# A change to a kernel

A Trainium2 kernel in raw Bass for eight cores. Each change is traced through the code before it is run; then its result is given, and at the end why.

## The reference

~~~python
import functools
import jax, jax.numpy as jnp
from jax import lax
import numpy as np
D_MODEL = 2048
BATCH = 4
SEQ = 2048
DEPTH = 1
DEC_BATCH = 128
DEC_SEQ = 8
PAST_LEN = 16384
PAGE_SIZE = 128
ATTN_WIDTH = D_MODEL // 2
CONV_CH = D_MODEL - ATTN_WIDTH
HEAD_DIM = 64
N_HEADS = ATTN_WIDTH // HEAD_DIM
N_KV_HEADS = max(1, N_HEADS // 4)
GROUP = N_HEADS // N_KV_HEADS
KV_WIDTH = N_KV_HEADS * HEAD_DIM
WINDOW = 128
BLOCK = 128
CONV_K = 3
D_FF = ((8 * D_MODEL // 3 + 255) // 256) * 256
IN_WIDTH = ATTN_WIDTH + 2 * KV_WIDTH + 3 * CONV_CH
SPLITS = [ATTN_WIDTH, ATTN_WIDTH + KV_WIDTH, ATTN_WIDTH + 2 * KV_WIDTH,
          ATTN_WIDTH + 2 * KV_WIDTH + CONV_CH, ATTN_WIDTH + 2 * KV_WIDTH + 2 * CONV_CH]
EPS = 1e-6
NEG = -1e30
kernel_name = "hymba_swa_sink_shortconv_convffn_step"
def _rmsnorm(x, g):
    xf = x.astype(jnp.float32)
    y = xf * lax.rsqrt(jnp.mean(xf * xf, axis=-1, keepdims=True) + EPS) * g.astype(jnp.float32)
    return y.astype(x.dtype)
def _alibi_slopes():
    h = jnp.arange(1, N_HEADS + 1, dtype=jnp.float32)
    return jnp.exp2(-8.0 * h / N_HEADS).reshape(N_KV_HEADS, GROUP)
def _sink_attend(q, k, v, dist, valid, sinks):
    s = jnp.einsum('...qkgd,...skd->...kgqs', q, k,
                   preferred_element_type=jnp.float32) * (HEAD_DIM ** -0.5)
    slopes = _alibi_slopes()[:, :, None, None]
    s = jnp.where(valid, s - slopes * dist, NEG)
    sink = sinks.astype(jnp.float32).reshape(N_KV_HEADS, GROUP)[:, :, None]
    m = jnp.maximum(jnp.max(s, axis=-1), sink)
    p = jnp.exp(s - m[..., None])
    denom = jnp.sum(p, axis=-1) + jnp.exp(sink - m)
    w = (p / denom[..., None]).astype(v.dtype)
    return jnp.einsum('...kgqs,...skd->...qkgd', w, v)
def _attend_prompt(q, k, v, sinks):
    b, t = q.shape[:2]
    nb = t // BLOCK
    qb = q.reshape(b, nb, BLOCK, N_KV_HEADS, GROUP, HEAD_DIM)
    def with_prev(a):
        a = a.reshape(b, nb, BLOCK, N_KV_HEADS, HEAD_DIM)
        prev = jnp.concatenate([jnp.zeros_like(a[:, :1]), a[:, :-1]], axis=1)
        return jnp.concatenate([prev, a], axis=2)
    qi = jnp.arange(BLOCK)[:, None]
    kj = jnp.arange(2 * BLOCK)[None, :]
    dist = qi - kj + BLOCK
    key_pos = jnp.arange(nb)[:, None, None] * BLOCK + kj[None] - BLOCK
    valid = (dist >= 0) & (dist <= WINDOW) & (key_pos >= 0)
    out = _sink_attend(qb, with_prev(k), with_prev(v), dist.astype(jnp.float32),
                       valid[:, None, None], sinks)
    return out.reshape(b, t, ATTN_WIDTH)
def _attend_sample(q, k, v, sinks, k_buf, v_buf):
    b, t = q.shape[:2]
    kk = jnp.concatenate([k_buf.astype(k.dtype), k], axis=1)
    vv = jnp.concatenate([v_buf.astype(v.dtype), v], axis=1)
    qi = jnp.arange(t)[:, None]
    kj = jnp.arange(WINDOW + t)[None, :]
    dist = qi + WINDOW - kj
    valid = (dist >= 0) & (dist <= WINDOW)
    out = _sink_attend(q.reshape(b, t, N_KV_HEADS, GROUP, HEAD_DIM), kk, vv,
                       dist.astype(jnp.float32), valid, sinks)
    return out.reshape(b, t, ATTN_WIDTH)
def _causal_dwconv(u, prev, w):
    t = u.shape[1]
    ext = jnp.concatenate([prev.astype(u.dtype), u], axis=1)
    out = w[0] * ext[:, 0:t]
    for j in range(1, CONV_K):
        out = out + w[j] * ext[:, j:j + t]
    return out, ext[:, t:]
def _layer(x, attend_fn, conv_prev, ffn_prev, g_attn_norm, w_in, attn_sinks, conv_w,
           g_out_attn, g_out_conv, w_out, g_ffn_norm, w_gate, w_up, ffn_conv_w, ffn_conv_b, w_down):
    b, t, _ = x.shape
    h = _rmsnorm(x, g_attn_norm)
    q, k, v, gate_b, gate_c, u_in = jnp.split(h @ w_in, SPLITS, axis=-1)
    k = k.reshape(b, t, N_KV_HEADS, HEAD_DIM)
    v = v.reshape(b, t, N_KV_HEADS, HEAD_DIM)
    attn = attend_fn(q, k, v, attn_sinks)
    conv_out, conv_state = _causal_dwconv(gate_c * u_in, conv_prev, conv_w)
    sconv = gate_b * conv_out
    mixed = jnp.concatenate([_rmsnorm(attn, g_out_attn), _rmsnorm(sconv, g_out_conv)], axis=-1)
    x = x + mixed @ w_out
    h = _rmsnorm(x, g_ffn_norm)
    a, ffn_state = _causal_dwconv(h @ w_gate, ffn_prev, ffn_conv_w)
    x = x + (jax.nn.silu(a + ffn_conv_b) * (h @ w_up)) @ w_down
    return x, k, v, conv_state, ffn_state
def setup_inputs(seed: int = 0) -> dict:
    key = jax.random.key(seed)
    ks = jax.random.split(key, 24)
    f32 = jnp.float32
    nrm = lambda k, shape, s=1.0: (jax.random.normal(k, shape, f32) * s).astype(f32)
    gain = lambda k, shape: 1.0 + 0.02 * jax.random.normal(k, shape, f32)
    return {
        "x_prompt": nrm(ks[0], (BATCH, SEQ, D_MODEL)),
        "x_sample": nrm(ks[1], (DEC_BATCH, DEC_SEQ, D_MODEL)),
        "cache_k_window": nrm(ks[2], (DEPTH, DEC_BATCH, WINDOW, N_KV_HEADS, HEAD_DIM)),
        "cache_v_window": nrm(ks[3], (DEPTH, DEC_BATCH, WINDOW, N_KV_HEADS, HEAD_DIM)),
        "state_conv": nrm(ks[4], (DEPTH, DEC_BATCH, CONV_K - 1, CONV_CH)),
        "state_ffn_conv": nrm(ks[5], (DEPTH, DEC_BATCH, CONV_K - 1, D_FF)),
        "g_attn_norm": gain(ks[6], (DEPTH, D_MODEL)),
        "w_in": nrm(ks[7], (DEPTH, D_MODEL, IN_WIDTH), D_MODEL ** -0.5),
        "attn_sinks": nrm(ks[8], (DEPTH, N_HEADS), 0.5),
        "conv_w": nrm(ks[9], (DEPTH, CONV_K, CONV_CH), CONV_K ** -0.5),
        "g_out_attn": gain(ks[10], (DEPTH, ATTN_WIDTH)),
        "g_out_conv": gain(ks[11], (DEPTH, CONV_CH)),
        "w_out": nrm(ks[12], (DEPTH, D_MODEL, D_MODEL), D_MODEL ** -0.5),
        "g_ffn_norm": gain(ks[13], (DEPTH, D_MODEL)),
        "w_gate": nrm(ks[14], (DEPTH, D_MODEL, D_FF), D_MODEL ** -0.5),
        "w_up": nrm(ks[15], (DEPTH, D_MODEL, D_FF), D_MODEL ** -0.5),
        "ffn_conv_w": nrm(ks[16], (DEPTH, CONV_K, D_FF), CONV_K ** -0.5),
        "ffn_conv_b": nrm(ks[17], (DEPTH, D_FF), 0.01),
        "w_down": nrm(ks[18], (DEPTH, D_FF, D_MODEL), D_FF ** -0.5),
        "g_final": gain(ks[19], (D_MODEL,)),
    }
def reference(x_prompt, x_sample, cache_k_window, cache_v_window, state_conv, state_ffn_conv,
              g_attn_norm, w_in, attn_sinks, conv_w, g_out_attn, g_out_conv, w_out,
              g_ffn_norm, w_gate, w_up, ffn_conv_w, ffn_conv_b, w_down, g_final):
    yp, ys = x_prompt, x_sample
    bp = x_prompt.shape[0]
    kwp, vwp, cvp, ffp = [], [], [], []
    kws, vws, cvs, ffs = [], [], [], []
    for l in range(DEPTH):
        w = (g_attn_norm[l], w_in[l], attn_sinks[l], conv_w[l], g_out_attn[l], g_out_conv[l],
             w_out[l], g_ffn_norm[l], w_gate[l], w_up[l], ffn_conv_w[l], ffn_conv_b[l], w_down[l])
        conv0 = jnp.zeros((bp, CONV_K - 1, CONV_CH), yp.dtype)
        ffn0 = jnp.zeros((bp, CONV_K - 1, D_FF), yp.dtype)
        yp, kp, vp, cp, fp = _layer(yp, _attend_prompt, conv0, ffn0, *w)
        kwp.append(kp[:, -WINDOW:])
        vwp.append(vp[:, -WINDOW:])
        cvp.append(cp)
        ffp.append(fp)
        att_s = functools.partial(_attend_sample, k_buf=cache_k_window[l], v_buf=cache_v_window[l])
        ys, k_s, v_s, c_s, f_s = _layer(ys, att_s, state_conv[l], state_ffn_conv[l], *w)
        kws.append(jnp.concatenate([cache_k_window[l].astype(k_s.dtype), k_s], axis=1)[:, -WINDOW:])
        vws.append(jnp.concatenate([cache_v_window[l].astype(v_s.dtype), v_s], axis=1)[:, -WINDOW:])
        cvs.append(c_s)
        ffs.append(f_s)
    y_prompt = _rmsnorm(yp, g_final)
    y_sample = _rmsnorm(ys, g_final)
    return (y_prompt, y_sample,
            jnp.stack(kwp), jnp.stack(vwp), jnp.stack(cvp), jnp.stack(ffp),
            jnp.stack(kws), jnp.stack(vws), jnp.stack(cvs), jnp.stack(ffs))
~~~

## The kernel

This version passes the check below. Parts that the changes do not touch are left out, as marked.

~~~python
import numpy as np
from contextlib import ExitStack
import concourse.bass as bass
import concourse.mybir as mybir
from concourse.bass_utils import run_bass_kernel_spmd
F32 = mybir.dt.float32
BF16 = mybir.dt.bfloat16
F16 = mybir.dt.float16
ALU = mybir.AluOpType
AF = mybir.ActivationFunctionType
AX = mybir.AxisListType
_ESZ = {F32: 4, BF16: 2, F16: 2}
# ... lines 13 to 16 left out
NC = 1154
# ... lines 18 to 21 left out
    __slots__ = ("eng", "fn", "deps", "dmadeps", "sig", "semval", "dma", "dsem", "dval", "prev_same_sem", "vc")
class Tracker:
# ... lines 24 to 38 left out
    def regions(self, ap):
# ... lines 40 to 47 left out
        ps, pn = pat[0]
# ... lines 49 to 58 left out
        while len(dims) > 1:
            st, cnt = dims[0]
# ... lines 61 to 65 left out
        ext = sum((c - 1) * abs(s) for s, c in dims)
        return [(name, p0, p0 + pn, s * esz, (s + ext + 1) * esz) for s in starts]
    def add(self, eng, fn, reads, writes, dma=None):
        op = _Op()
        op.eng = eng
# ... lines 71 to 86 left out
        for (name, p0, p1, b0, b1) in rregs:
# ... lines 88 to 91 left out
        for (name, p0, p1, b0, b1) in wregs:
# ... lines 93 to 102 left out
        for (name, p0, p1, b0, b1) in rregs:
# ... lines 104 to 149 left out
    def emit(self):
# ... lines 151 to 156 left out
        def wait(eng, sem, val):
            key = (eng, id(sem))
# ... lines 159 to 162 left out
        for op in self.ops:
            eng = op.eng
            need = []
            for e, j in op.deps.items():
                need.append((self.csem[e], self.ops[j].semval))
            for j in op.dmadeps:
                p = self.ops[j]
                need.append((p.dsem, p.dval))
            if op.dma is not None and op.prev_same_sem is not None:
                p = self.ops[op.prev_same_sem]
                need.append((p.dsem, p.dval))
# ... lines 174 to 192 left out
    def dma(self, q, out, in_, after=(), wr=()):
        eo = self.eobj[q]
        return self.add(q, lambda: eo.dma_start(out=out, in_=in_), [in_, *after], [out, *wr], dma=q)
    def mm(self, out, lhsT, rhs, start=True, stop=True, skip=False):
        nc = self.nc
        kw = {"skip_group_check": True} if skip else {}
        return self.add("pe", lambda: nc.tensor.matmul(out, lhsT, rhs, start=start, stop=stop, **kw), [lhsT, rhs], [out])
# ... lines 200 to 202 left out
    def act(self, out, in_, func, bias=None, scale=1.0, accum_out=None):
        nc = self.nc
        kw = {}
        rd = [in_]
        if bias is not None:
            kw["bias"] = bias
            if not isinstance(bias, (int, float)):
                rd.append(bias)
        if not isinstance(scale, (int, float)):
            rd.append(scale)
        kw["scale"] = scale
        wr = [out]
        if accum_out is not None:
            kw["accum_out"] = accum_out
            wr.append(accum_out)
        return self.add("act", lambda: nc.scalar.activation(out=out, in_=in_, func=func, **kw), rd, wr)
    def tt(self, eng, out, in0, in1, op):
        eo = self.eobj[eng]
        return self.add(eng, lambda: eo.tensor_tensor(out=out, in0=in0, in1=in1, op=op), [in0, in1], [out])
    def ts(self, eng, out, in0, s1, s2, op0, op1=None):
# ... lines 223 to 232 left out
    def stt(self, eng, out, in0, scalar, in1, op0, op1):
        eo = self.eobj[eng]
        rd = [in0, in1]
        if not isinstance(scalar, (int, float)):
            rd.append(scalar)
        return self.add(eng, lambda: eo.scalar_tensor_tensor(out=out, in0=in0, scalar=scalar, in1=in1, op0=op0, op1=op1), rd, [out])
    def copy(self, eng, out, in_):
        if eng == "act":
            nc = self.nc
            return self.add("act", lambda: nc.scalar.copy(out=out, in_=in_), [in_], [out])
        eo = self.eobj[eng]
        return self.add(eng, lambda: eo.tensor_copy(out=out, in_=in_), [in_], [out])
# ... lines 245 to 253 left out
V_GA, V_GF, V_GOC, V_CW, V_FW, V_FB, V_GN, V_N = 0, 16, 32, 40, 64, 196, 240, 256
# ... lines 255 to 266 left out
C_GA = C_SH + 16
# ... lines 268 to 271 left out
O_ONE = 1024
# ... lines 273 to 278 left out
O_Z = O_P + 74864
assert O_BC + 2688 <= O_WR and O_C + 9472 <= O_WR
TY = [(0, 258), (258, 514), (514, 770), (770, 1026), (1026, 1282)]
VT = [(0, 2)] + [(2 + 128 * i, 130 + 128 * i) for i in range(9)] + [(1154, 1282)]
# ... lines 283 to 296 left out
DSL = ((("U", 0), ("C", 0)), (("B", 0), ("U", 1)), (("Q", 4), ("Q", 5)), (("C", 1), ("B", 1)), (("Q", 6), ("Q", 7)),
# ... lines 298 to 300 left out
def build_nc(same_engine_sync=True):
    nc = bass.Bass("TRN2", target_bir_lowering=False)
    with ExitStack() as es:
        T = Tracker(nc, es, same_engine_sync=same_engine_sync)
# ... lines 305 to 325 left out
        x2_d = nc.dram_tensor("x2s", [16, 128, NC], F32).ap()
# ... lines 327 to 341 left out
        psall = es.enter_context(nc.psum_tensor("psb", [128, 4096], F32))
        psb = [psall[:, 512 * i:512 * i + 512] for i in range(8)]
        def V(off, shape, dt=F32):
            n = 1
            for s in shape:
                n *= s
            nb = n * _ESZ[dt]
            assert off % 4 == 0 and nb % 4 == 0 and off + nb <= ARENA_BYTES, (off, shape)
            a = arena[:, off // 4:(off + nb) // 4]
            if dt != F32:
                a = a.bitcast(dt)
            if len(shape) == 2:
                a = a.rearrange("p (a b) -> p a b", a=shape[0])
            elif len(shape) == 3:
                a = a.rearrange("p (a b c) -> p a b c", a=shape[0], b=shape[1])
            elif len(shape) == 4:
                a = a.rearrange("p (a b c d) -> p a b c d", a=shape[0], b=shape[1], c=shape[2])
            return a
# ... lines 360 to 367 left out
        onesf = V(O_ONE, [128])
# ... lines 369 to 371 left out
        def col(o):
            return cfv(o, 1)
# ... lines 374 to 405 left out
        mixedT = V(O_Z, [16, NC], F16)
        assert O_H2 == O_Z + 36928
        O_E = O_H2
        accB = V(O_H2 + 8192, [NC])
# ... lines 410 to 414 left out
        aS = V(O_H2 + 52696, [128])
# ... lines 416 to 431 left out
        def wput(i, dst, src, after=()):
# ... lines 433 to 454 left out
        def h_in(t, q):
            a, b = TY[t]
            W = b - a
# ... lines 458 to 469 left out
        def ssum(t, q):
            W = TY[t][1] - TY[t][0]
            T.mm(psb[7][:, 0:W], onesf, sqx[q % 2][:, 0, 0:W], start=(q == 0), stop=(q == 3))
        def rstd1(t):
            W = TY[t][1] - TY[t][0]
# ... lines 475 to 512 left out
        def v_ps(i, bk):
            c0, c1 = VT[i]
            o = 0 if i < 3 else 256 * ((i + 1) % 2)
            return psb[bk[i if i < 3 else 0]][0:c1 - c0, o:o + 256]
        def vq(t, q, bk):
            for i in v_tiles(t):
                c0, c1 = VT[i]
                for k in range(4 * q, 4 * q + 4):
                    T.mm(v_ps(i, bk), hT[:, k, c0:c1], wk(1, k, 0, 256), start=(k == 0), stop=(k == 15), skip=True)
        def v_post(t, bk):
            for i in v_tiles(t):
                c0, c1 = VT[i]
# ... lines 525 to 529 left out
        def v_task(t):
            bk = [rb()]
            for i in v_tiles(t):
                c0, c1 = VT[i]
# ... lines 534 to 536 left out
        def q_mm(qc, t, si, bank, k0=0, k1=16):
# ... lines 538 to 552 left out
        def osum(t, o_):
            W = OW[t]
# ... lines 555 to 557 left out
        def osums(t, n0=0, n1=4):
# ... lines 559 to 639 left out
        T.copy("dve", identh, ident)
        T.tt("dve", ST, ST, cfv(C_SK, 16), ALU.add)
        T.act(ST, ST, AF.Exp)
        T.tt("dve", SH, cfv(C_SH, 16), cfv(C_SK, 16), ALU.add)
        T.act(SH, SH, AF.Exp)
        T.tt("dve", STs.rearrange("p (c t) -> p c t", c=8), STs.rearrange("p (c t) -> p c t", c=8),
             bc_mid(cfv(C_SF, 8), 8), ALU.add)
        T.act(STs, STs, AF.Exp)
        T.dma("sp", goab, goa_d.partition_broadcast(128))
        abank = {"i": 0}
        def ab2():
            b = 4 + 2 * (abank["i"] % 2)
            abank["i"] += 1
            return b
        def load_cache(pr):
            T.dma("pool", KTs, ckt_d[pr].rearrange("p (a b) -> p a b", a=16))
            T.dma("pool", Vc.rearrange("p a b -> p (a b)"), cvt_d[pr])
        def att_S(pr, G, g):
            b0 = ab2()
            for op in range(2):
                for bl in range(2):
                    n = 2 * G + bl + 1
                    q0 = 2 + 128 * (n - 1)
                    k0 = 130 + 128 * (n - 1) - 128 * op
                    for half in range(2):
                        pb = 64 * half
                        T.mm(psb[b0 + half][:, (op * 2 + bl) * 128:(op * 2 + bl + 1) * 128],
                             KT[pb:pb + 64, pr, k0:k0 + 128], mixedT[pb:pb + 64, 4 * pr + g, q0 - 0:q0 + 128])
            def exps():
                for half in range(2):
                    h = 8 * pr + 4 * half + g
                    for op in range(2):
                        T.act(Ef_(half, g)[:, op * 256:op * 256 + 256],
                              psb[b0 + half][:, op * 256:op * 256 + 256], AF.Exp,
                              bias=col((C_BO if op == 0 else C_BP) + h), scale=0.125)
            def masks():
                m = cb[:, B_MF:B_MF + 512] if G == 0 else cb[:, B_M:B_M + 512]
                for half in range(2):
                    T.tt("dve", Ef_(half, g), Ef_(half, g), m, ALU.mult)
            return exps, masks
        def Ef_(half, g):
            return V(O_E + (half * 4 + g) * 1024, [512], BF16)
        ai = {"i": 0}
        def att_PV(pr, G, bl):
            n = 2 * G + bl + 1
            b0 = ab2()
            for g in range(4):
                for half in range(2):
                    j = 2 * pr + half
                    for op in range(2):
                        oo = psb[b0 + half][:, g * 65:g * 65 + 65]
                        lt = Ef_(half, g)[:, (op * 2 + bl) * 128:(op * 2 + bl + 1) * 128]
                        vt = n + 1 - op
                        T.mm(oo, lt, vtm[:, vt, j * 65:(j + 1) * 65], start=(op == 0), stop=(op == 1), skip=True)
            i_ = ai["i"] % 2
            ai["i"] += 1
            c0 = 2 + 128 * (n - 1)
            A_ = mixedT[:, 4 * pr:4 * pr + 4, c0:c0 + 128]
            def fin():
                for half in range(2):
                    dn = den[:, i_ * 8 + half * 4:i_ * 8 + half * 4 + 4]
                    v = psb[b0 + half][:, 0:260].rearrange("p (g d) -> p g d", g=4)
                    T.tt("dve", dn, v[:, :, 64], ST[:, 8 * pr + 4 * half:8 * pr + 4 * half + 4], ALU.add)
                    T.recip(dn, dn)
                    T.tt("dve", A_[:, :, 64 * half:64 * half + 64], v[:, :, 0:64], bc_mid(dn, 64), ALU.mult)
                T.act(junk.rearrange("p (g d) -> p g d", g=4), A_, AF.Square, accum_out=ssqA[:, n, pr:pr + 1])
            return fin
# ... lines 707 to 712 stand in the diff
            if n == 0:
                T.stt("dve", Abf[pr][0:2], Ah[pr][0:2], rAc[0:2, 0:1], goab[0:2, pr * 512:(pr + 1) * 512], ALU.mult, ALU.mult)
            else:
                c0 = 2 + 128 * (n - 1)
                T.stt("dve", Abf[pr].rearrange("p (g d) -> p g d", g=4), mixedT[:, 4 * pr:4 * pr + 4, c0:c0 + 128], rAc[:, n:n + 1],
                      goab[:, pr * 512:(pr + 1) * 512].rearrange("p (g d) -> p g d", g=4), ALU.mult, ALU.mult)
        def trans(n, pr):
            pt = psb[ab2()].bitcast(F16)
            m, c0 = (2, 0) if n == 0 else (128, 2 + 128 * (n - 1))
            for g in range(4):
                T.tr(pt[:, g * m:(g + 1) * m], Abf[pr][0:m, g * 128:(g + 1) * 128], identh[0:m, 0:m])
            T.copy("act", mixedT[:, pr * 4:pr * 4 + 4, c0:c0 + m], pt[:, 0:4 * m].rearrange("p (g t) -> p g t", g=4))
        def halo_S(pr):
            b0 = ab2()
            for half in range(2):
                pb = 64 * half
                T.mm(psb[b0 + half][:, 0:8], KT[pb:pb + 64, pr, 2:130], mixedT[pb:pb + 64, 4 * pr:4 * pr + 4, 0:2])
                T.mm(psb[b0 + half][0:2, 8:16], KT[pb:pb + 64, pr, 0:2], mixedT[pb:pb + 64, 4 * pr:4 * pr + 4, 0:2])
            def soft():
                for half in range(2):
# ... lines 733 to 738 stand in the diff
        def halo_PV(pr):
            b0 = ab2()
            for g in range(4):
                for half in range(2):
                    j = 2 * pr + half
                    s = slice(half * 8 + g * 2, half * 8 + g * 2 + 2)
                    oo = psb[b0 + half][0:2, g * 65:g * 65 + 65]
                    T.mm(oo, EhO[:, s], vtm[:, 1, j * 65:(j + 1) * 65], start=True, stop=False, skip=True)
                    T.mm(oo, EhP[0:2, s], vtm[0:2, 0, j * 65:(j + 1) * 65], start=False, stop=True, skip=True)
# ... lines 748 to 750 left out
            def fin():
                for half in range(2):
                    dn = den[0:2, i_ * 8 + half * 4:i_ * 8 + half * 4 + 4]
                    v = psb[b0 + half][0:2, 0:260].rearrange("p (g d) -> p g d", g=4)
                    T.tt("dve", dn, v[:, :, 64], SH[0:2, 8 * pr + 4 * half:8 * pr + 4 * half + 4], ALU.add)
                    T.recip(dn, dn)
                    T.tt("dve", A3[0:2, :, half, :], v[:, :, 0:64], bc_mid(dn, 64), ALU.mult)
                T.act(junk[0:2], Ah[pr][0:2], AF.Square, accum_out=ssqA[0:2, 0, pr:pr + 1])
            return fin
        Ec = [V(O_E + i * 1024, [16, 4, 8], BF16) for i in range(2)]
        En = [V(O_E + 2048 + i * 1024, [16, 4, 8], BF16) for i in range(2)]
        sS = V(O_E + 4096, [512])
        sqS = V(O_E + 6144, [512])
        def samp_S(pr, half):
            b0 = ab2()
            pb = 64 * half
            pc, pn = psb[b0], psb[b0 + 1]
            for s in range(16):
                T.mm(pc[:, s * 32:(s + 1) * 32], KTs[pb:pb + 64, s, :],
                     mixedT[pb:pb + 64, 4 * pr:4 * pr + 4, 1026 + 8 * s:1034 + 8 * s])
            T.mm(pn[:, :], KT[pb:pb + 64, pr, 1154:1282], mixedT[pb:pb + 64, 4 * pr:4 * pr + 4, 1026:1154])
            def soft():
# ... lines 773 to 783 stand in the diff
            return soft
        def samp_PV(pr):
            b0 = ab2()
            X, Y = psb[b0], psb[b0 + 1]
            for half in range(2):
                pb = 64 * half
                j = 2 * pr + half
                en = En[half].rearrange("p a b c -> p (a b c)")
                ec = Ec[half].rearrange("p a b c -> p (a b c)")
                T.mm(X[pb:pb + 64, :], vtm[:, 10, j * 65:j * 65 + 64], en, start=True, stop=False, skip=True)
                for s in range(16):
                    T.mm(X[pb:pb + 64, s * 32:(s + 1) * 32], Vc[:, s, pb:pb + 64], ec[:, s * 32:(s + 1) * 32],
                         start=False, stop=(s == 15), skip=True)
                T.mm(Y[pb:pb + 64, :], onesb, en, start=True, stop=False, skip=True)
                T.mm(Y[pb:pb + 64, :], onesb, ec, start=False, stop=True, skip=True)
            F, R = Af[0], Af[1]
# ... lines 800 to 808 stand in the diff
                          scale=col(C_GA + pr * 4 + g))
                T.act(sqS, F, AF.Square)
                sq4 = sqS.rearrange("p (s g t) -> p s g t", s=16, g=4)
                aV = aS.rearrange("p (s t) -> p s t", s=16)
# ... lines 813 to 816 left out
                    T.tt("pool", aV, aV, sq4[:, :, 1, :], ALU.add)
                T.tt("pool", aV, aV, sq4[:, :, 2, :], ALU.add)
                T.tt("pool", aV, aV, sq4[:, :, 3, :], ALU.add)
            return fin
# ... lines 821 to 828 stand in the diff
        PROD = (("P1", 0, 0), ("P2", 1, 2), ("P6", 0, 5), ("P5", 2, 1), ("P7", 0, 4), ("P3", 2, 3), ("P4", 0, 6))
        def wop(s, name, k):
# ... lines 831 to 838 left out
        def dmm(s, u, p):
            name, bi, q = PROD[p]
            W = OW[u]
# ... lines 842 to 855 left out
        def ub(c):
            return V(CB[UB[c]], [1188])
        def cbuf(c):
            return V(CB[CBf[c]], [1188])
        def bb(c):
            return V(CB[BB[c]], [1156])
        def x16(ap):
            return ap.rearrange("p (s t) -> p s t", s=16)
        def evict(s, u, p):
            name, bi, q = PROD[p]
            W = OW[u]
            ps = psb[bank(s, u, bi)][:, 0:W]
            sa, sb = [x[:, 0:W] for x in tE[u]]
            def put(ci, h, tmp):
                kind, c = DSL[s][ci]
# ... lines 871 to 879 left out
                for o_, sl, g_ in parts:
                    i0, i1 = ps[:, sl], None if tmp is None else tmp[:, sl]
                    if g_:
                        i0 = x16(i0)
                        i1 = None if i1 is None else x16(i1)
                    if tmp is None:
                        T.copy("act", o_, i0)
                    else:
                        T.tt("dve", o_, i0, i1, ALU.add)
            if name in ("P1", "P5"):
                T.copy("act", sa, ps)
            elif name == "P6":
                T.copy("act", sb, ps)
# ... lines 893 to 895 left out
                put(1, 1, sa)
            elif name == "P3":
# ... lines 898 to 904 stand in the diff
            return x16(buf[:, 1028:1188])
        def conv(c):
            U, C = ub(c), cbuf(c)
            L = 1186
            def mulu():
                T.tt("dve", C[:, 0:1028], C[:, 0:1028], U[:, 0:1028], ALU.mult)
                T.tt("dve", ext(C)[:, :, 2:10], ext(C)[:, :, 2:10], x16(U[:, 1028:1156]), ALU.mult)
                T.copy("act", ext(C)[:, :, 0:2], scT[:, c, :].rearrange("p (s r) -> p s r", s=16))
            def tap0():
                T.act(U[:, 0:L], C[:, 0:L], AF.Copy, scale=col(V_CW + c))
                kept(c)
            def tap(j):
                T.stt("dve", U[:, 0:L], C[:, j:j + L], col(V_CW + 8 * j + c), U[:, 0:L], ALU.mult, ALU.add)
            return [mulu, tap0, lambda: tap(1), lambda: tap(2)]
        def kept(c):
            C = cbuf(c)
            T.copy("pool", cuk[:, c, 0:2], C[:, 1026:1028])
            T.copy("pool", cuk[:, c, 2:34].rearrange("p (s r) -> p s r", s=16), ext(C)[:, :, 8:10])
# ... lines 923 to 954 stand in the diff
        def later(n, f):
            queue.append([clock["n"] + n, f])
        def run_due():
            for it in [x for x in queue if x[0] <= clock["n"]]:
                queue.remove(it)
                it[1]()
# ... lines 961 to 968 stand in the diff
                return
            if kind == "S":
                ex, mk = att_S(*st[2:])
                ex()
                later(2, mk)
            elif kind == "PV":
                later(1, att_PV(*st[2:]))
# ... lines 976 to 990 stand in the diff
                later(1, samp_PV(st[2]))
# ... lines 992 to 998 stand in the diff
                EV.setdefault((s, q + n), []).append(f)
        where = {kc: s for s in range(NS) for kc in DSL[s]}
        for s in range(NS - 2):
            for q, n in ((8, 0), (9, 1), (10, 2), (12, 3)):
                at(s, q, lambda s=s, n=n: wsum(5 + s, n))
# ... lines 1004 to 1016 stand in the diff
            if s == 0:
                at(s, 0, lambda: load_cache(0))
# ... lines 1019 to 1025 stand in the diff
            while apos["i"] < len(att) and apos["w"] < AW * frac:
                apos["w"] += att[apos["i"]][0]
                step(att[apos["i"]])
                apos["i"] += 1
        last = []
        for s in range(NS - 2):
# ... lines 1032 to 1040 stand in the diff
        assert apos["i"] == len(att)
        def pair(b, W):
            return psall[:, b * 512:b * 512 + 1024].rearrange("p (h c) -> p h c", h=2)[:, :, 0:W]
        def conv7(u):
            U, C = ub(7), cbuf(7)
            c0, c1 = ((0, 578), (578, 1186))[u]
            def mulu():
                if u == 0:
                    T.tt("dve", C[:, 0:580], C[:, 0:580], U[:, 0:580], ALU.mult)
                else:
                    T.tt("dve", C[:, 580:1028], C[:, 580:1028], U[:, 580:1028], ALU.mult)
                    T.tt("dve", ext(C)[:, :, 2:10], ext(C)[:, :, 2:10], x16(U[:, 1028:1156]), ALU.mult)
                    T.copy("act", ext(C)[:, :, 0:2], scT[:, 7, :].rearrange("p (s r) -> p s r", s=16))
            def tap0():
                T.act(U[:, c0:c1], C[:, c0:c1], AF.Copy, scale=col(V_CW + 7))
                if u == 1:
                    kept(7)
# ... lines 1058 to 1076 stand in the diff
            for h in range(2):
                c = c0 + h * W
                T.mm(psb[2 * u + h][:, 0:W], onesf, accB[:, c:c + W], start=True, stop=False)
                T.mm(psb[2 * u + h][:, 0:W], onesf, bb(7)[:, c + 2:c + 2 + W], start=False, stop=True)
            ln = V(O_H2 + 48056, [2, 290])[:, :, 0:W]
            T.act(ln, pair(2 * u, W), AF.Ln, bias=epsc, scale=1.0 / 1024)
# ... lines 1083 to 1090 stand in the diff
        XE = [O_H2 + 5880, O_H2 + 12808, O_P + 63200, O_P + 51328] + [O_H2 + 28432 + i * RWB for i in range(3)]
        XM = [O_P + 12288 + i * RWB for i in range(5)]
# ... lines 1093 to 1118 left out
        def wo_mm(i, h, k0, k1):
            oc, t = ROWS[i]
            a = TA[t][h]
            W = TW[t]
# ... lines 1123 to 1127 left out
        def wo_post(i):
            oc, t = ROWS[i]
            W = TW[t]
# ... lines 1131 to 1135 left out
            else:
                sq = sqw[i % 2][:, :, 0:W]
# ... lines 1138 to 1144 left out
            st = lambda q: T.dma(q, x2_d[oc][:, a:a + 2 * W], x2.rearrange("p h c -> p (h c)"),
# ... lines 1146 to 1154 left out
        def r2_calc(t, b):
            W = TW[t]
# ... lines 1157 to 1163 left out
        def hnorm(eng, t, q, k0=0, k1=8):
            W = TW[t]
            v = hq[t][:, q, k0:k1, 0:W]
            T.tt(eng, v, v, rps[t][:, q % 2].unsqueeze(1).to_broadcast([128, k1 - k0, W]), ALU.mult)
        def hsum(t, o_, a_, b_, eng="dve"):
            W = TW[t]
# ... lines 1170 to 1194 left out
        class BG:
# ... lines 1196 to 1206 left out
            def tick(self, used=0.0):
                self.now += 1
                self.credit = min(self.credit + self.rate - used, 1.0)
                while self.credit > 0:
                    held = set()
                    for n_, it in enumerate(self.q):
                        if it[3] in held:
                            continue
                        if it[0] <= self.now and self.done.get(it[3], -9) + it[4] <= self.now:
                            self.q.pop(n_)
                            self.credit -= it[1]
                            self.done[it[3]] = self.now
                            it[2]()
                            break
                        held.add(it[3])
                    else:
                        return
# ... lines 1224 to 1236 left out
        aft = {}
        def on(u, n, *fns):
            aft.setdefault((u, n), []).extend(fns)
        for n, f in enumerate(c6):
            on(0, n, f)
        for n in range(4):
            on(0, 2 + n, lambda n=n: wsum(WINS - 1, n))
        for u in range(2):
            c7 = conv7(u)
            for n, f in enumerate(c7):
                on(u, 6 + n, f)
# ... lines 1248 to 1256 stand in the diff
        on(1, 6, lambda: wload(WINS + 2))
        on(1, 13, lambda: wload(WINS + 3), lambda: wload(WINS + 4))
        seq = []
        for n in range(7):
            seq += [A_seq[2 * n], A_seq[2 * n + 1], B_seq[n]]
        for n in range(7):
# ... lines 1263 to 1269 stand in the diff
                    wo_mm(*it)
# ... lines 1271 to 1282 stand in the diff
            xwload()
        assert not queue
# ... lines 1285 to 1323 left out
        def ext(buf):
            return buf[:, 1026:1186].rearrange("p (s t) -> p s t", s=16)
        PROD = (("P1", 0, 0), ("P2", 1, 2), ("P6", 0, 5), ("P5", 2, 1), ("P7", 0, 4), ("P3", 2, 3), ("P4", 0, 6))
        def wA(A, B, S, inplace):
            def f(name, k):
                if name == "P1":
                    return A[:, B[0] + k, 0:128]
                if name == "P2":
                    return A[:, B[1] + k, 0:128]
                if name == "P4":
                    return A[:, B[1] + k, 128:256]
                if name == "P5":
                    return A[:, B[0] + k, 128:256] if inplace else S[:, 3, k, :]
                return S[:, {"P6": 1, "P7": 0, "P3": 2}[name], k, :]
# ... lines 1338 to 1352 left out
        def gpost(kind, p, t):
            W = TW[t]
# ... lines 1355 to 1639 left out
        T.act(r3[1], r3[1], AF.Exp, scale=-0.5)
# ... lines 1641 to 1658 left out
        for oc in range(16):
            A = dA(24 + oc // 2)
            c0 = (oc % 2) * 128
# ... lines 1662 to 1732 left out
def kernel(x_prompt, x_sample, cache_k_window, cache_v_window, state_conv, state_ffn_conv,
# ... lines 1734 to 1771 left out
    for half in range(2):
# ... lines 1773 to 1785 left out
    for c in range(8):
        b, half = c // 2, c % 2
# ... lines 1788 to 1794 left out
        cv = cv_all[16 * c:16 * (c + 1)]
# ... lines 1796 to 1817 left out
    R = res.results
# ... lines 1819 to 1829 left out
        b, half = c // 2, c % 2
# ... lines 1831 to 1852 left out
~~~

## The check

Each version is built for the chip and then run in the instruction-level simulator with its race detector on. The run must end, and the outputs must be finite and agree with the reference within bounds. A version can fail by a data race, a semaphore race, a deadlock, NaN or inf, wrong values, a read of memory that it has not written, or a refusal by the build. The simulator fills memory that was never written with NaN and refuses most reads of bytes that still belong to an earlier tile.

## Change 1, to the kernel above

~~~diff
--- before.py
+++ after.py
@@ -707,6 +707,8 @@
         def rA_calc(n0, n1, np_=128):
             l_ = lnA[0:np_, n0:n1]
             T.tt("dve", l_, ssqA[0:np_, n0:n1, 0], ssqA[0:np_, n0:n1, 1], ALU.add)
+            later(2, lambda: rA_act(l_, n0, n1, np_))
+        def rA_act(l_, n0, n1, np_):
             T.act(l_, l_, AF.Ln, bias=epsc[0:np_], scale=1.0 / 1024)
             T.act(rAc[0:np_, n0:n1], l_, AF.Exp, scale=-0.5)
         def a_norm(n, pr):
@@ -733,6 +735,8 @@
                     s = slice(pr * 16 + half * 8, pr * 16 + half * 8 + 8)
                     T.stt("dve", eho[:, half * 8:half * 8 + 8], psb[b0 + half][:, 0:8], 0.125, cfv(C_HO, 32)[:, s], ALU.mult, ALU.add)
                     T.stt("dve", ehp[0:2, half * 8:half * 8 + 8], psb[b0 + half][0:2, 8:16], 0.125, cfv(C_HP, 32)[0:2, s], ALU.mult, ALU.add)
+                later(2, soft2)
+            def soft2():
                 T.act(EhO, eho, AF.Exp)
                 T.act(EhP[0:2], ehp[0:2], AF.Exp)
             return soft
@@ -773,11 +777,13 @@
                 kv = 2 * pr + half
                 T.stt("dve", sS.rearrange("p (s q) -> p s q", s=16), pc[:, :].rearrange("p (s q) -> p s q", s=16), 0.125,
                       cfv(C_SC + kv * 32, 32).unsqueeze(1).to_broadcast([128, 16, 32]), ALU.mult, ALU.add)
-                T.act(Ec[half].rearrange("p a b c -> p (a b c)"), sS, AF.Exp)
+                later(2, lambda: T.act(Ec[half].rearrange("p a b c -> p (a b c)"), sS, AF.Exp))
                 for g in range(4):
                     h = 8 * pr + 4 * half + g
                     T.act(En[half][:, :, g, :], pn[:, g * 128:(g + 1) * 128].rearrange("p (s t) -> p s t", s=16), AF.Exp,
                           bias=col(C_BN + h), scale=0.125)
+                later(3, soft2)
+            def soft2():
                 m = maskN.rearrange("p (s t) -> p s t", s=16)
                 for g in range(4):
                     T.tt("dve", En[half][:, :, g, :], En[half][:, :, g, :], m, ALU.mult)
@@ -800,9 +806,15 @@
             def fin():
                 T.tt("dve", F.rearrange("p (s q) -> p s q", s=16), Y[:, :].rearrange("p (s q) -> p s q", s=16),
                      STs[:, pr * 32:(pr + 1) * 32].unsqueeze(1).to_broadcast([128, 16, 32]), ALU.add)
+                later(2, fin1)
+            def fin1():
                 T.act(R, F, AF.Ln)
                 T.act(R, R, AF.Exp, scale=-1.0)
+                later(2, fin2)
+            def fin2():
                 T.tt("dve", F, X[:, :], R, ALU.mult)
+                later(2, fin3)
+            def fin3():
                 Fv = F.rearrange("p (s g t) -> p g s t", s=16, g=4)
                 for g in range(4):
                     T.act(mixedT[:, pr * 4 + g, 1026:1154].rearrange("p (s t) -> p s t", s=16), Fv[:, g], AF.Copy,
@@ -821,8 +833,12 @@
         def samp_r():
             ps = psb[ab2()][:, 0:128]
             T.mm(ps, onesf, aS)
+            later(2, lambda: samp_r2(ps))
+        def samp_r2(ps):
             T.act(rS, ps, AF.Ln, bias=epsc, scale=1.0 / 1024)
             T.act(rS, rS, AF.Exp, scale=-0.5)
+            later(2, samp_r3)
+        def samp_r3():
             m = mixedT[:, 0:8, 1026:1154]
             T.tt("dve", m, m, rS.unsqueeze(1).to_broadcast([128, 8, 128]), ALU.mult)
         NS = len(DSL)
@@ -898,7 +914,7 @@
                 put(0, 1, sb)
             elif s == NS - 1:
                 c0, c1 = (2, 290) if u == 0 else (580, 868)
-                T.tt("dve", bb(7)[:, c0:c1], ps[:, W - c1 + c0:W], ub(7)[:, c0 - 2:c1 - 2], ALU.mult)
+                T.tt("dve", mixedT[:, 15, c0 - 2:c1 - 2], ps[:, W - c1 + c0:W], ub(7)[:, c0 - 2:c1 - 2], ALU.mult)
             else:
                 put(1, 0, None)
         def ext(buf):
@@ -923,32 +939,41 @@
         def bmul(c):
             B, A_ = bb(c), ub(c)
             def mul():
-                T.tt("dve", B[:, 2:1028], B[:, 2:1028], A_[:, 0:1026], ALU.mult)
-                T.tt("dve", x16(B[:, 1028:1156]), x16(B[:, 1028:1156]), ext(A_)[:, :, 0:8], ALU.mult)
-            def mix():
-                T.act(mixedT[:, 8 + c, :], B[:, 2:1156], AF.Copy, scale=col(V_GOC + c))
+                bmulx(c, 2, 1156)
             def sq():
-                if c == 0:
-                    T.act(accB, B[:, 2:1156], AF.Square)
-                else:
-                    T.act(B[:, 2:1156], B[:, 2:1156], AF.Square)
-                    T.tt("pool", accB, accB, B[:, 2:1156], ALU.add)
-            return [mul, mix, sq]
+                bsq(c, 2, 1156)
+            return [mul, sq]
+        def bmulx(c, c0, c1):
+            B, A_, m = bb(c), ub(c), mixedT[:, 8 + c]
+            if c0 < 1028:
+                e = min(c1, 1028)
+                T.tt(BM, m[:, c0 - 2:e - 2], B[:, c0:e], A_[:, c0 - 2:e - 2], ALU.mult)
+            if c1 > 1028:
+                T.tt(BM, x16(m[:, 1026:1154]), x16(B[:, 1028:1156]), ext(A_)[:, :, 0:8], ALU.mult)
+        def bsq(c, c0, c1):
+            m = mixedT[:, 8 + c, c0 - 2:c1 - 2]
+            if c == 0:
+                T.act(accB[:, c0 - 2:c1 - 2], m, AF.Square)
+                return
+            T.act(bb(c)[:, c0:c1], m, AF.Square)
+            if c < 7:
+                T.tt("pool", accB[:, c0 - 2:c1 - 2], accB[:, c0 - 2:c1 - 2], bb(c)[:, c0:c1], ALU.add)
+        BM = "dve"
         def att_seq(pr):
             out = []
             for G in range(4):
                 for g in range(4):
-                    out.append((2.6, "S", pr, G, g))
-                out.append((1.5, None))
-                out.append((1.5, "PV", pr, G, 0))
-                out.append((1.5, "PV", pr, G, 1))
+                    out.append((2.1 if pr == 0 else 2.6, "S", pr, G, g))
+                f = 1.2 if pr == 0 else 1.5
+                out += [(f, None), (f, "PV", pr, G, 0), (f, "PV", pr, G, 1)]
                 if pr == 1:
                     out.append((1.0, "R", 2 * G + 1))
-                out.append((1.0, None))
+                out.append((1.0 if pr else 0.8, None))
                 if G == 0 and pr == 1:
-                    out += [(1.0, "HS", 0), (1.0, "HP", 0), (1.0, "HS", 1), (1.0, "HP", 1), (1.0, "HR")]
+                    out += [(1.0, "HS", 0), (4.0, None), (1.0, "HP", 0), (1.0, "HS", 1), (4.0, None), (1.0, "HP", 1), (1.0, "HR")]
                 if G == 2 - pr:
-                    out += [(2.0, "SS", pr, 0), (2.0, "SS", pr, 1), (2.0, None), (3.0, "SP", pr)]
+                    f = 0.8 if pr == 0 else 1.0
+                    out += [(2.5 * f, "SS", pr, 0), (2.5 * f, "SS", pr, 1), (5.0 * f, None), (3.0 * f, "SP", pr), (4.0 * f, None)]
             return out
         queue = []
         clock = {"n": 0}
@@ -961,8 +986,8 @@
         def norms(n):
             later(2, lambda: a_norm(n, 0))
             later(3, lambda: a_norm(n, 1))
-            later(4, lambda: trans(n, 0))
-            later(5, lambda: trans(n, 1))
+            later(6, lambda: trans(n, 0))
+            later(7, lambda: trans(n, 1))
         def step(st):
             kind = st[1]
             if kind is None:
@@ -976,15 +1001,15 @@
             elif kind == "R":
                 n = st[2]
                 later(2, lambda: rA_calc(n, n + 2))
-                later(2, lambda: norms(n))
-                later(5, lambda: norms(n + 1))
+                later(4, lambda: norms(n))
+                later(8, lambda: norms(n + 1))
             elif kind == "HS":
                 later(1, halo_S(st[2]))
             elif kind == "HP":
                 later(1, halo_PV(st[2]))
             elif kind == "HR":
                 later(2, lambda: rA_calc(0, 1, 2))
-                later(2, lambda: norms(0))
+                later(4, lambda: norms(0))
             elif kind == "SS":
                 later(1, samp_S(st[2], st[3]))
             else:
@@ -992,7 +1017,7 @@
                 if st[2] == 0:
                     later(3, lambda: load_cache(1))
                 else:
-                    later(4, samp_r)
+                    later(12, samp_r)
         EV = {}
         def at(s, q, *fns):
             for n, f in enumerate(fns):
@@ -1004,13 +1029,12 @@
         for c in range(6):
             s0 = max(where["U", c], where["C", c]) + 1
             cv = conv(c)
-            at(s0, 0, cv[0], cv[1])
-            at(s0, 3, cv[2])
-            at(s0, 4, cv[3])
+            for q, f in zip((0, 2, 4, 5), cv):
+                at(s0, q, f)
             s1 = where["B", c] + 1
-            if s1 < NS:
-                q = 6 if s1 == s0 else 1
-                at(s1, q, *bmul(c))
+            q = 7 if s1 == s0 else 1
+            for n, f in enumerate(bmul(c)):
+                at(s1, q + 2 * n, f)
         for s in range(NS):
             if s < NS - 2:
                 at(s, 13, lambda s=s: wload(s + 7))
@@ -1019,7 +1043,7 @@
         att = att_seq(0) + att_seq(1)
         apos = {"i": 0, "w": 0.0}
         AW = sum(x[0] for x in att)
-        AQ = 12 * 14 - 8
+        AQ = 12 * 14 - 4
         def tick(frac):
             clock["n"] += 1
             run_due()
@@ -1032,9 +1056,9 @@
             for q in range(14):
                 p, u = q // 2, q % 2
                 dmm(s, u, p)
-                tick((14 * s + q + 1) / AQ)
                 if last:
                     evict(*last.pop())
+                tick((14 * s + q + 1) / AQ)
                 last.append((s, u, p))
                 for f in EV.get((s, q), ()):
                     f()
@@ -1058,19 +1082,6 @@
             def tap(j):
                 T.stt("dve", U[:, c0:c1], C[:, c0 + j:c1 + j], col(V_CW + 8 * j + 7), U[:, c0:c1], ALU.mult, ALU.add)
             return [mulu, tap0, lambda: tap(1), lambda: tap(2)]
-        def bmulx(c, c0, c1):
-            B, A_ = bb(c), ub(c)
-            if c0 < 1028:
-                e = min(c1, 1028)
-                T.tt("dve", B[:, c0:e], B[:, c0:e], A_[:, c0 - 2:e - 2], ALU.mult)
-            if c1 > 1028:
-                T.tt("dve", x16(B[:, 1028:1156]), x16(B[:, 1028:1156]), ext(A_)[:, :, 0:8], ALU.mult)
-        def bmix(c, c0, c1):
-            B = bb(c)
-            T.act(mixedT[:, 8 + c, c0 - 2:c1 - 2], B[:, c0:c1], AF.Copy, scale=col(V_GOC + c))
-            T.act(B[:, c0:c1], B[:, c0:c1], AF.Square)
-            if c == 6:
-                T.tt("pool", accB[:, c0 - 2:c1 - 2], accB[:, c0 - 2:c1 - 2], B[:, c0:c1], ALU.add)
         def rB(u):
             W = TW[u]
             c0 = TA[u][0]
@@ -1083,8 +1094,9 @@
             T.act(accB[:, c0:c0 + 2 * W].rearrange("p (h c) -> p h c", h=2), ln, AF.Exp, scale=-0.5)
         def mixn(eng, k0, k1, u):
             a, b = ((0, 578), (578, 1154))[u]
-            m = mixedT[:, k0:k1, a:b]
-            T.tt(eng, m, m, accB[:, a:b].unsqueeze(1).to_broadcast([128, k1 - k0, b - a]), ALU.mult)
+            for k in range(k0, k1):
+                m = mixedT[:, k, a:b]
+                T.stt(eng, m, m, col(V_GOC + k - 8), accB[:, a:b], ALU.mult, ALU.mult)
         WOU = [(0, 0), (1, 0), (2, 0), (3, 0), (0, 1), (1, 1), (4, 0), (5, 0), (2, 1), (6, 0), (3, 1), (7, 0),
                (4, 1), (5, 1), (6, 1), (7, 1)]
         ROWS = [(2 * s_ + e_, t_) for s_, t_ in WOU for e_ in range(2)]
@@ -1248,9 +1260,9 @@
             h1 = ((290, 580), (868, 1156))[u]
             fu = ((2, 580), (580, 1156))[u]
             h0 = ((2, 290), (580, 868))[u]
-            on(u, 11, lambda h1=h1: bmulx(7, *h1), lambda h1=h1: bmix(7, *h1))
-            on(u, 12, lambda fu=fu: bmulx(6, *fu), lambda fu=fu: bmix(6, *fu))
-            on(u, 13, lambda h0=h0: bmix(7, *h0))
+            on(u, 11, lambda h1=h1: bmulx(7, *h1), lambda h1=h1: bsq(7, *h1))
+            on(u, 12, lambda fu=fu: bmulx(6, *fu), lambda fu=fu: bsq(6, *fu))
+            on(u, 13, lambda h0=h0: bsq(7, *h0))
         on(0, 13, xwload, lambda: later(1, lambda: rB(0)))
         for k in range(8):
             on(0, 13, lambda k=k: later(2 + k // 2, lambda: mixn("dve", 8 + k, 9 + k, 0)))
@@ -1263,7 +1275,6 @@
             seq.append(B_seq[7 + n])
             if n in (1, 2, 3, 4):
                 seq.append(W_seq[n - 1])
-        queue.clear()
         for it in seq + [None]:
             if it is not None:
                 if len(it) == 4:
@@ -1271,12 +1282,14 @@
                 else:
                     dmm(*it)
             clock["n"] += 1
-            run_due()
+            todo = []
             if last:
                 s, u, p = last.pop()
                 evict(s, u, p)
-                for f in aft.get((u, 7 * (s - NS + 2) + p), ()):
-                    f()
+                todo = aft.get((u, 7 * (s - NS + 2) + p), ())
+            run_due()
+            for f in todo:
+                f()
             if it is not None and len(it) == 3:
                 last.append(it)
         for _ in range(13):
~~~

### Trace

1. Hunks in order.
- rA_calc: the Ln/Exp on lnA and rAc move to `rA_act`, 2 ticks later.
- halo_S: the Exps into EhO/EhP move to `soft2`, +2.
- samp_S: the Exp of sS into Ec moves +2, and the En masks move +3.
- samp_PV: `fin` is split into fin, fin1, fin2, fin3, each 2 ticks after the last. X and Y are PSUM banks; F and R are Af.
- samp_r: the PSUM read moves +2 and the multiply +2 more.
- evict: the last P4 goes into `mixedT[:, 15]` instead of bb(7).
- bmul, bmulx, bsq: the product is written to mixedT unscaled, and its square to B.
- att_seq: new weights. norms: trans at +6/+7. step: norms at +4/+8, samp_r at +12.
- conv events respaced, AQ = 164, evict before tick.
- bmix is removed, and mixn takes V_GOC by `stt`. Tail: `queue.clear()` is gone, and run_due sits between evict and aft.

2. Tick arithmetic. For pr 0 a G costs 4·2.1 + 3·1.2 + 0.8 = 12.8; four make 51.2, and the sample group adds 2 + 2 + 4 + 2.4 + 3.2 = 13.6, giving 64.8. For pr 1 a G costs 4·2.6 + 4.5 + 1 + 1 = 16.9; four make 67.6, the halo group adds 13 and the sample group 17, giving 97.6. AW = 162.4, so a tick is worth 162.4/164 = 0.9902. An item whose start weight is w runs at the first t with w < 0.9902·t. The clock rises by one per tick, then `run_due()`, then the items.

3. rA_calc. R at r queues rA_calc at r+2 and norms at r+4. At r+2 `later(2, ... rA_act)` falls due at r+4. norms(n) itself only queues, and a_norm comes at r+6, after rAc is written. Closed by `later(2, lambda: a_norm(n, 0))`.

4. Halo. HS at t runs soft at t+1 and soft2 at t+3. HP starts 5.0 weight later, at least t+5, so EhO is written before halo_PV's matmuls. The weight `(4.0, None)` closes this.

5. samp_S, pr 0. SS starts at weights 38.4 and 40.4: ticks 39 and 41. soft of half 0 writes sS at 40; its Exp is due at 42. soft of half 1 is also due at 42 and rewrites sS. Which comes first? The list comprehension keeps queue order. The Exp was appended at 40 and the second soft at 41, so the Exp is emitted first. SP is at weight 46.4, tick 47, after the second half's Exp (44) and masks (45). For pr 1, SS at weights 111.6 and 114.1 gives 113 and 116: Exp at 116, next soft at 117. Sound.

6. sqS and sS lie inside the Ef_ area (O_E+6144 is Ef_(1,2)). pr 0: fin3 at 47+7 = 54. The S items of G=3 start at 52.0, 54.1, 56.2, that is ticks 53, 55, 57; g=2 at 57 is the first into sqS, after its readers at 54. For pr 1 fin3 is at 130, and the S items fall at 130, 133, 136. No overlap there either.

7. X and Y over the new delay. `b0 = ab2()` gives pair 4/5 or 6/7 alternately, so the second ab2 call after SP returns the same b0. fin reads Y at SP+1, but `T.tt("dve", F, X[:, :], R, ALU.mult)` now runs in fin2 at SP+5. Do two ab2 calls fall in those five ticks?
pr 0: SP at 47, next S at 53; no trans is queued, since R belongs to pr 1. fin2 at 52 is in time.

8. pr 1. The group stands at G = 1, right after `(1.0, "R", 3)` and a None. R's start weight is 64.8 + 29.9 + 10.4 + 4.5 = 109.6; 109.6/0.9902 = 110.68, tick 111. SP's start is 109.6 + 1 + 1 + 2.5 + 2.5 + 5 = 121.6; 122.80, tick 123. So fin at 124, fin1 at 126, fin2 at 128.
R at 111 queues norms(3) at 115 and norms(4) at 119. norms(4) queues `later(6, ... trans(n, 0))` and `later(7, ... trans(n, 1))`: ticks 125 and 126. norms(3) gives 121 and 122, before SP.
Thus SP takes pair P at 123, trans(4,0) takes the other pair at 125, and trans(4,1) takes P at 126. `pt = psb[ab2()].bitcast(F16)` is then the bank of X.

9. What does it write? For n=4, m=128, four `T.tr` into `pt[:, g*m:(g+1)*m]`: 512 fp16 columns, 1024 bytes, on 128 partitions. That is fp32 columns 0 to 255 of X. fin2 is emitted two ticks later and reads them. X's columns are ordered sample, g, t with 32 per sample, so samples 0 to 7 of each core lose heads 8 to 15.

10. Could the tracker save it? Dependences come from the order of `add`: the tr writes X's bytes first, then the DVE multiply reads them. The program order itself is wrong, so synchronising it orders the wrong read. No race arises from this, and the bytes are all written, so no unwritten read either.

11. Are the values finite? The words are pairs of fp16 seen as fp32. Normalised attention entries below about 1 in size carry patterns under 0x3C00, giving fp32 below about 0.008; such numbers times R stay finite. No fp16 finite pattern reaching fp32's NaN range (0x7F80) can occur at these sizes. The Trainium skill's PSUM page says a transpose of 2-byte elements overwrites and never accumulates, so nothing of X survives in those columns. Attention there becomes nearly zero, and aS, summed from sqS, is wrong too, which misscales the rest of those tokens.

12. samp_r. It runs at 135, S at 136 takes the other pair, and samp_r2 reads at 137. S at 138 takes the same pair, later. No trans falls between 126 and 137: the next R, in G = 2, starts at weight 128.6 + 14.9 = 143.5, tick 145. Good.

13. bmulx writes mixedT[8+c] unscaled, bsq squares it, and mixn multiplies by `col(V_GOC + k - 8)`, columns 32 to 39, the same gain columns mix and bmix used. For c = 7 the squares stay in bb(7), which rB's second matmul reads; c = 6 is added to accB, since 6 < 7. For the h0 half, evict writes mixedT before bsq at (u,13). BM is assigned before any call runs. `stt` with a [128,1] column and two SBUF inputs is a form already used. These hold.

14. Conv events: q 0, 2, 4, 5 for the taps, then bmul at 7 and 9 or 1 and 3, all below 14. Evict now precedes tick, with no PSUM bank of ab2 named in the printed part.

15. Weighing. One fault is found, in step 8, fixed by the emission order on every schedule: X's bank is overwritten by trans(4,1) before fin2 multiplies it. It is synchronised and finite, so the forecast is a clean run whose sample outputs for half of each core's sequences disagree with the reference. The bank arithmetic rests on printed lines only.

Verdict before the run: it gives wrong values (chance of passing: 6 in 100).

### Result

The version gave wrong values.

~~~text
output 0 (4, 2048, 2048): relative error 1.523e-03 (under 2e-2 is asked for); farthest at (2, 539, 746): 0.6099278330802917 for 0.6192286014556885
output 1 (128, 8, 2048): relative error 1.590e-01 (under 2e-2 is asked for); farthest at (5, 3, 392): -1.3144396543502808 for 1.081602931022644
output 2 (1, 4, 128, 4, 64): relative error 2.924e-04 (under 2e-2 is asked for); farthest at (0, 0, 11, 3, 18): -2.4276950359344482 for -2.42637300491333
output 3 (1, 4, 128, 4, 64): relative error 3.602e-04 (under 2e-2 is asked for); farthest at (0, 1, 81, 1, 26): 1.311482310295105 for 1.3130754232406616
output 4 (1, 4, 2, 1024): relative error 1.313e-03 (under 2e-2 is asked for); farthest at (0, 3, 1, 876): 3.3865935802459717 for 3.400371789932251
output 5 (1, 4, 2, 5632): relative error 1.636e-03 (under 2e-2 is asked for); farthest at (0, 2, 1, 3424): -0.7492495179176331 for -0.7576764225959778
output 6 (1, 128, 128, 4, 64): relative error 7.340e-05 (under 2e-2 is asked for); farthest at (0, 4, 124, 0, 5): 0.8964393734931946 for 0.8978034257888794
output 7 (1, 128, 128, 4, 64): relative error 9.018e-05 (under 2e-2 is asked for); farthest at (0, 95, 125, 3, 40): -1.1878509521484375 for -1.1860860586166382
output 8 (1, 128, 2, 1024): relative error 1.312e-03 (under 2e-2 is asked for); farthest at (0, 68, 0, 63): 8.96792984008789 for 8.9812650680542
output 9 (1, 128, 2, 5632): relative error 1.526e-01 (under 2e-2 is asked for); farthest at (0, 17, 0, 2552): -0.4369070529937744 for 1.5187716484069824
~~~

## Trying a fix

Step 8 already names the fault. Outputs 1 and 9, at 1.590e-01 and 1.526e-01, are sample results; their farthest entries, samples 5 and 17, are local samples 5 and 1, within the samples 0 to 7 of step 9. `fin` must take X out of PSUM together with Y.

~~~diff
--- before.py
+++ after.py
@@ -807,4 +807,5 @@
                 T.tt("dve", F.rearrange("p (s q) -> p s q", s=16), Y[:, :].rearrange("p (s q) -> p s q", s=16),
                      STs[:, pr * 32:(pr + 1) * 32].unsqueeze(1).to_broadcast([128, 16, 32]), ALU.add)
+                T.copy("dve", sS, X[:, :])
                 later(2, fin1)
             def fin1():
@@ -813,5 +814,5 @@
                 later(2, fin2)
             def fin2():
-                T.tt("dve", F, X[:, :], R, ALU.mult)
+                T.tt("dve", F, sS, R, ALU.mult)
                 later(2, fin3)
             def fin3():
~~~

At ticks 48 and 124 `fin` now reads both banks, before the transposes of ticks 125 and 126. `sS` is idle by then: its last Exps come at 44 and 119, and the S items that rewrite `Ef_(1, 0)` come at 53 and 130, after `fin2` at 52 and 128. No space is added. A left-out alias or a second sample fault hidden by this one remains the risk, which seems small. Chance of passing: 90 in 100.

The patched version passed the check.

The run confirms the patch: with `X` read in `fin`, all outputs pass, though the patched version was not run on a chip. It cures the fault and keeps the whole split, at the cost of one extra DVE copy per `samp_PV`. "`fin` must take X out" is too strong: `fin2` could still read `X` if `ab2` withheld that pair until then, or if `trans(4, 1)` were emitted after tick 128.

## Why change 1 failed

The deciding rule is the code's own: `ab2` hands out two bank pairs in strict turn and keeps no record of readers still to be emitted, so a pair is safe only while its last reader is emitted before the pair's next user. Before the change one `fin`, a tick after SP, read `Y` and `X` together, which protected these lines. A chip executing the failing order loses the same data; the Trainium skill's PSUM page says such transposes overwrite.

The trace in hindsight. The forecast was right, and step 8 decided it; its ticks recount. The spared prompt output and the two sample indices fit step 9's columns.

Step 11 reckons only with "Normalised attention entries below about 1 in size", and its "Attention there becomes nearly zero" is false: `rAc` normalises to mean square about 1 over 1024, so entries above 1 occur. The fp16 value 2.0, pattern 0x4000, heads an fp32 word of about 2.0, and 4.0 one of about 512. The finite conclusion survives: 0x7F80 is beyond fp16's finite patterns, so the fp32 words are finite. `fin3` then stores into the fp16 `mixedT`, whose range is smaller. Step 11 does not reckon with that store; the finite errors in the result show that no overflow reached the outputs.

Step 1 says of `bsq` that the square goes "to B". That is false for c = 0, where `bsq` writes it straight into `accB`. The forecast does not rest on it.

Step 14 limits its bank claim to the printed part; `bank`, which `evict` calls, is defined in left-out lines. The patched version passed with the respaced events and the moved `evict` unchanged, so the check found no further fault in them.

To carry over. When a change splits a routine into delayed stages, list every later read of a rotating PSUM bank and count the allocations made by all other queued work before the last of those reads.
